# A change to a kernel

A Trainium2 kernel in raw Bass. Each change is traced through the code before it is run; then its result is given, and at the end why.

## The inputs

From the reference program:

~~~python
D_MODEL = 1024
BATCH = 1
SEQ = 256
DEPTH = 1
DEC_BATCH = 1
DEC_SEQ = 1024
PAST_LEN = 128
GLA_HEADS = 4
GLA_DK = D_MODEL // 8
GLA_DV = D_MODEL // 4
GLA_QK_W = GLA_HEADS * GLA_DK
GLA_V_W = GLA_HEADS * GLA_DV
GLA_RANK = 16
GLA_TAU = 16.0
GLA_CHUNK = 64
DILATED_GROUPS = ((128, 1), (512, 4), (2048, 16))
N_GROUPS = len(DILATED_GROUPS)
ATT_HEADS = 4
ATT_HD = 128
ATT_W = N_GROUPS * ATT_HEADS * ATT_HD
ATT_OUT_W = ATT_HEADS * ATT_HD
ATT_QBLOCK = 64
NEG_INF = -1e30
D_FF = 4 * D_MODEL
PLE_DIM = 256
RMS_EPS = 1e-6
IN_SIZES = (GLA_QK_W, GLA_QK_W, GLA_V_W, GLA_V_W, GLA_RANK, GLA_RANK,
            ATT_W, ATT_W, ATT_W, D_MODEL, D_MODEL)
D_IN = sum(IN_SIZES)
kernel_name = "hybrid_gla_dilated_attn_encoder"
_drawn_inputs = setup_inputs
def setup_inputs(seed: int = 0) -> dict:
    key = jax.random.key(seed)
    ks = jax.random.split(key, 24)
    f32 = jnp.float32
    def nrm(k, shape, scale):
        return jax.random.normal(k, shape, f32) * scale
    def gain(k, shape):
        return 1.0 + 0.05 * jax.random.normal(k, shape, f32)
    return {
        "x_prompt": nrm(ks[0], (BATCH, SEQ, D_MODEL), 1.0),
        "x_sample": nrm(ks[1], (DEC_BATCH, DEC_SEQ, D_MODEL), 1.0),
        "p_prompt": nrm(ks[2], (DEPTH, BATCH, SEQ, PLE_DIM), 1.0),
        "p_sample": nrm(ks[3], (DEPTH, DEC_BATCH, DEC_SEQ, PLE_DIM), 1.0),
        "norm_mix_g": gain(ks[4], (D_MODEL,)),
        "w_in": nrm(ks[5], (D_MODEL, D_IN), D_MODEL ** -0.5),
        "gla_wa2_f": nrm(ks[6], (GLA_RANK, GLA_QK_W), GLA_RANK ** -0.5),
        "gla_ba_f": nrm(ks[7], (GLA_QK_W,), 0.1),
        "gla_wa2_b": nrm(ks[8], (GLA_RANK, GLA_QK_W), GLA_RANK ** -0.5),
        "gla_ba_b": nrm(ks[9], (GLA_QK_W,), 0.1),
        "gla_norm_g": gain(ks[10], (GLA_DV,)),
        "attn_qnorm_g": gain(ks[11], (N_GROUPS, ATT_HD)),
        "attn_knorm_g": gain(ks[12], (N_GROUPS, ATT_HD)),
        "w_branch_a": nrm(ks[13], (GLA_V_W, D_MODEL), GLA_V_W ** -0.5),
        "w_branch_b": nrm(ks[14], (ATT_OUT_W, D_MODEL), ATT_OUT_W ** -0.5),
        "w_out": nrm(ks[15], (D_MODEL, D_MODEL), D_MODEL ** -0.5),
        "norm_mlp_g": gain(ks[16], (D_MODEL,)),
        "w_mlp1": nrm(ks[17], (D_MODEL, D_FF), D_MODEL ** -0.5),
        "w_mlp2": nrm(ks[18], (D_FF, D_MODEL), D_FF ** -0.5),
        "norm_ple_g": gain(ks[19], (D_MODEL,)),
        "w_ple_gate": nrm(ks[20], (D_MODEL, D_MODEL), D_MODEL ** -0.5),
        "w_ple_proj": nrm(ks[21], (PLE_DIM, D_MODEL), PLE_DIM ** -0.5),
    }
def setup_inputs(seed=0):
    import zlib
    import numpy as np
    out = dict(_drawn_inputs(seed))
    spreads = {}
    factors = {'gla_ba_f': 5.698,
     'gla_ba_b': 5.756,
     'gla_norm_g': 3.433,
     'attn_qnorm_g': 8.0,
     'attn_knorm_g': 8.0,
     'norm_ple_g': 26.935}
    for name, (base, spread) in spreads.items():
        noise = np.random.default_rng([zlib.crc32(name.encode()), seed]).standard_normal(out[name].shape)
        drawn = base * np.exp(spread * noise) if base else spread * noise
        out[name] = __import__('jax').numpy.asarray(drawn.astype(out[name].dtype))
    for name, factor in factors.items():
        out[name] = (out[name] * factor).astype(out[name].dtype)
    return out
~~~

## The kernel

This version passes the check below. Parts that the changes do not touch are left out, as marked.

~~~python
from contextlib import ExitStack
import concourse.bass as bass
from concourse import mybir
ALU = mybir.AluOpType
ACT = mybir.ActivationFunctionType
F32 = mybir.dt.float32
FR = mybir.dt.float32r
U8 = mybir.dt.uint8
I32 = mybir.dt.int32
P = 128
MAP_BYTES = 212736
EPS = 1e-6
MASKED = 1e32
class Chain:
    def __init__(self):
        self.n, self.base = 0, 0
    def value(self):
        self.n += 1
        return self.base + self.n + 1
    def enter(self, i, per):
        self.before, self.per, self.n = self.n, per, 0
        self.base = self.base + self.before + i * per
    def leave(self, times, start):
        assert self.n == self.per, (self.n, self.per)
        self.base, self.n = start + times * self.per, 0
def encoder(nc, a, out_p, out_s):
    D = a["x_sample"].shape[2]
    TS, TP = a["x_sample"].shape[1], a["x_prompt"].shape[1]
    T = TS + TP
    KT = D // P
    NT = T // P
    H = 4
    DK, DV = 128, 256
    RANK = a["gla_wa2_f"].shape[0]
    CHUNKS = [(0, 512), (512, 512), (1024, 256)]
    FF = a["w_mlp1"].shape[1]
    PLE = a["p_sample"].shape[3]
    BLK = NT
    C_GQ = 0
    C_GK = C_GQ + H * DK
    C_GV = C_GK + H * DK
    C_GG = C_GV + H * DV
    C_LR = C_GG + H * DV
    C_AQ = C_LR + 2 * RANK
    C_AK = C_AQ + 3 * H * P
    C_AV = C_AK + 3 * H * P
    C_GATE = C_AV + 3 * H * P
    SLOTS = 18
    N_HEAD = 1
    N_REST = N_HEAD + H * SLOTS
    REST = 2 * KT - 3 * H
    N_C1 = N_REST + REST
    N_C2 = N_C1 + 2 * KT
    N_D = N_C2 + KT
    ROUNDS = FF // (2 * P)
    N_E = N_D + 4 * ROUNDS
    def slab_chunks(n):
        return 3 * n
    with ExitStack() as ctx:
        first = {}
        def sem(name, start=1):
            s = ctx.enter_context(nc.semaphore(name))
            first[s] = start
            return s
        base = (nc.sbuf_base + 31) // 32 * 32
        ctx.enter_context(nc.sbuf_tensor("whole_map", [P, MAP_BYTES // 4], F32))
        ROW = T * 4
        O_HLO = KT * ROW
        O_WHI = 2 * KT * ROW
        O_WLO = O_WHI + 8192
        O_RAW = O_WLO + 8192
        O_WORK = O_RAW + 4096
        O_SMALL = O_WORK + 18 * ROW
        def at(name, shape, dt, off):
            return nc.alloc_sbuf_tensor_at(name, shape, dt, offset=base + off)
# ... lines 76 to 82 left out
        ar = work[:, 6:18, :]
# ... lines 84 to 94 left out
        def small(name, shape, dt=F32):
            size = 1
            for s in shape[1:]:
                size *= s
            size *= 1 if dt == U8 else 4
            t = at(name, shape, dt, pos[0])
            pos[0] += (size + 31) // 32 * 32
            return t
# ... lines 103 to 109 left out
        state = at("state", [P, 2, 2, DV], F32, shared + 3072)
# ... lines 111 to 128 left out
        ebl = small("ebl", [P, 2, T // 64])
# ... lines 130 to 143 left out
        bank = [ctx.enter_context(nc.psum_tensor(f"bank{i}", [P, 512], F32)) for i in range(8)]
        def dram(name, shape):
            return nc.dram_tensor(name, shape, F32, kind="Internal").ap()
# ... lines 147 to 172 left out
        pool_own, dve_own, act_own = sem("pool_own"), sem("dve_own"), sem("act_own")
        sp_passed, pool_passed, act_passed, dve_passed = (
            sem("sp_passed"), sem("pool_passed"), sem("act_passed"), sem("dve_passed"))
# ... lines 176 to 188 left out
        scores_done, max_done, exp_done = sem("scores_done"), sem("max_done"), sem("exp_done")
        prt_done, prt_read, pv_done, o_read = sem("prt_done"), sem("prt_read"), sem("pv_done"), sem("o_read")
        stt_done, stt_read, stat_stored = sem("stt_done"), sem("stt_read"), sem("stat_stored", 16)
        cst_loaded, cexp_in, cexp_out, cw_ready = sem("cst_loaded", 0), sem("cexp_in"), sem("cexp_out"), sem("cw_ready")
        cw_stored, wb_loaded, ob_ready, ob_stored = sem("cw_stored", 16), sem("wb_loaded", 0), sem("ob_ready"), sem("ob_stored", 0)
        gate_stored = sem("gate_stored", 16)
        rest_stored = sem("rest_stored", 0)
        carry_ready = sem("carry_ready")
        head_loaded = sem("head_loaded", 0)
        lr_done, y_read, prep_a, prep_d = sem("lr_done"), sem("y_read"), sem("prep_a"), sem("prep_d")
        tile_ready = sem("tile_ready")
        gvt_done, gvn_ready = sem("gvt_done"), sem("gvn_ready")
        pre_done, kdn_ready, a_ready = sem("pre_done"), sem("kdn_ready"), sem("a_ready")
        u_done, s_ready, o_done, go_copied, go_added = (
            sem("u_done"), sem("s_ready"), sem("o_done"), sem("go_copied"), sem("go_added"))
        osq_sum, osq_ready, oss_done, gate_ready, head_done, oa_stored = (
            sem("osq_sum"), sem("osq_ready"), sem("oss_done"), sem("gate_ready"), sem("head_done"), sem("oa_stored", 16))
        ob_loaded, oa_loaded = sem("ob_loaded", 0), sem("oa_loaded", 0)
        c_high, c_low = sem("c_high"), sem("c_low")
        g_loaded, g_sig = sem("g_loaded", 0), sem("g_sig")
# ... lines 209 to 218 left out
        def seqs(row):
            return row[:, 0:TS], row[:, TS:T]
        def queries(row, g, b):
            s, p = seqs(row)
            if g == 0:
                return s[:, P * b:P * b + P] if b < 8 else p[:, P * (b - 8):P * (b - 7)]
            if g == 1:
                if b < 8:
                    return s.rearrange("p (l r) -> p r l", r=4)[:, b % 4, P * (b // 4):P * (b // 4) + P]
                return p.rearrange("p (l r) -> p r l", r=4)[:, 2 * (b - 8):2 * (b - 7), :]
            if b < 8:
                return s.rearrange("p (l r) -> p r l", r=16)[:, 2 * b:2 * b + 2, :]
            return p.rearrange("p (l r) -> p r l", r=16)[:, 8 * (b - 8):8 * (b - 7), :]
        def window(g, b):
            if g == 0:
                ln, l0 = (TS, P * b) if b < 8 else (TP, P * (b - 8))
            elif g == 1 and b < 8:
                ln, l0 = TS // 4, P * (b // 4)
            else:
                return None
            return l0, max(0, l0 - 64), min(ln, l0 + 192), ln
        def block_at(g, b):
            return TS // 4 * (b % 4) + P * (b // 4) if g == 1 and b < 8 else P * b
        def keys(row, g, b):
            w = window(g, b)
            if w is None:
                return row[:, P * b:P * b + P]
            seq = (0 if b < 8 else TS) if g == 0 else TS // 4 * (b % 4)
            return row[:, seq + w[1]:seq + w[2]]
        def by_residue(row, g, c):
            dil = (1, 4, 16)[g]
            s, p = seqs(row)
            if c == 2:
                return p.rearrange("p (r l) -> p r l", r=dil)
            n = 512 // dil
            return s.rearrange("p (r l) -> p r l", r=dil)[:, :, c * n:c * n + n]
        def value_tile(g, m):
            if g == 0 and m in (0, 8):
                s0, s1 = (0, TS) if m == 0 else (TS, T)
            elif g == 1 and m < 8 and m % 2 == 0:
                s0, s1 = TS // 4 * (m // 2), TS // 4 * (m // 2 + 1)
            elif g == 0:
                return [(P * m - 64, P * m + 64)]
            elif g == 1 and m < 8:
                return [(TS // 4 * (m // 2) + 64, TS // 4 * (m // 2) + 192)]
            else:
                return [(P * m, P * m + P)]
            return [(s1 - P, s1), (s0, s0 + 64)]
# ... lines 267 to 282 left out
        def like(flat, shaped):
            if len(shaped.shape) == 3:
                return flat.rearrange("p (j l) -> p j l", j=shaped.shape[1])
            return flat
        def x_row(e):
            return work[:, 17, :] if e else x_next[:]
        WB = (6, 7, 9)
        carry = ar[:, 8, :].rearrange("p (c l) -> p c l", l=64)
        keyvals = work[:, 12:14, :].rearrange("p a t -> p (a t)").rearrange("p (n v) -> p n v", v=DV)
        k_cross = ar[:, 10, :].rearrange("p (d t l) -> p d t l", d=2, l=64)
        q_second = ar[:, 11, :].rearrange("p (d t l) -> p d t l", d=2, l=64)
        o_gla = ar[:, 8:10, :]
        T_BLOCK, BSTEP = 6, 4
        T_STAT = T_BLOCK + BSTEP * BLK
        T_LR = (268, 287)
        T_DECAY = (277, 316)
        T_QK = (281, 324)
        T_CW = 272
        T_COMBINE = 292
        T_VT = 310
        T_GLA, GSTEP = 345, 6
        T_OUT = T_GLA + GSTEP * NT
        X_TILES = [(t0 // P, (t0 + tw) // P) for t0, tw in CHUNKS]
        REST_ROWS = (16, 17, 0, 1)
        Z_OF = [0, 1, 2, 3, 4, 5, 0, 1, 2, 3, 4, 5, 0, 1, 2, 3, 4, 5]
        ctx.enter_context(nc.allow_non_contiguous_dma(reason="small vectors and softmax statistics"))
        block = ctx.enter_context(nc.Block())
        @block.sync
        def _(sp):
            def load(n, src, width=1024, first=False):
                if not first:
                    sp.wait_ge(w_split, n + 1)
                    sp.sem_inc(sp_passed, 1)
                sp.dma_start(w_raw[:, 0:width].rearrange("p (k n) -> p k n", n=src.shape[2]), src).then_inc(w_loaded, 16)
# ... lines 317 to 346 left out
        def _(pool):
# ... lines 348 to 426 left out
            def store_gate(n, zrow, rows, stored):
                pool.wait_ge(evac, slab_chunks(n + 1) + 1)
                pool.sem_inc(pool_passed, 1)
                pool.dma_start(gate_d[rows, :], work[:, zrow, :]).then_inc(stored, 16)
# ... lines 431 to 452 left out
            with pool.Fori(0, H) as h:
# ... lines 454 to 461 left out
                pool.sem_inc(pool_passed, 1)
                nc.gpsimd.memset(ar[:, 8, :], 1.0).then_inc(pool_own, 1)
                pool.wait_ge(pool_own, own.value())
                pool.sem_inc(pool_passed, 1)
                nc.gpsimd.memset(carry[:, :, 0:1], 0.0).then_inc(carry_ready, 1)
                for g in range(3):
                    store_stats(h, g)
                pool.wait_ge(stat_stored, 16 * 12 * (h + 1) + 16)
                pool.sem_inc(pool_passed, 1)
                pool.dma_start(cst[:], stat_d.rearrange("m g (p j) -> p (m g) j", j=NT)).then_inc(cst_loaded, 16)
                pool.wait_ge(prep_d, 8 * h + 3)
                pool.sem_inc(pool_passed, 1)
                nc.gpsimd.memset(carry[:, :, 0:1], 1.0).then_inc(pool_own, 1)
                pool.wait_ge(pool_own, own.value())
                pool.sem_inc(pool_passed, 1)
                nc.gpsimd.memset(carry[:, :, 63:64], 0.0).then_inc(carry_ready, 1)
                pool.wait_ge(cw_ready, h + 2)
                pool.sem_inc(pool_passed, 1)
                pool.dma_start(wgt_d.rearrange("g (p j) -> p g j", j=NT), cw[:, 0:3, :]).then_inc(cw_stored, 16)
                pool.wait_ge(cw_stored, 16 * (h + 1) + 16)
                pool.sem_inc(pool_passed, 1)
                for g in range(3):
                    pool.dma_start(ar[:, WB[g], :], wgt_d[g, :].partition_broadcast(P)).then_inc(wb_loaded, 16)
                pool.wait_ge(ob_ready, h + 2)
                pool.sem_inc(pool_passed, 1)
                pool.dma_start(ob_d[bass.ds(h * P, P), :], ar[:, 3, :]).then_inc(ob_stored, 16)
                for j in range(3):
                    store_gate(N_HEAD + h * SLOTS + 15 + j, Z_OF[15 + j], bass.ds(h * (3 * P) + j * P, P), gate_stored)
                pool.wait_ge(head_done, h + 2)
                pool.sem_inc(pool_passed, 1)
                for v in range(2):
                    pool.dma_start(oa_d[bass.ds(h * DV + v * P, P), :], ar[:, 8 + v, :]).then_inc(oa_stored, 16)
            own.leave(H, start)
# ... lines 495 to 509 left out
            def load_x(j, e):
                if isinstance(j, int):
                    if e:
                        pool.wait_ge(m_done, 3 * KT + 1)
                        pool.sem_inc(pool_passed, 1)
                else:
                    pool.wait_ge(mm_done, slab_chunks(N_C2 - 1 + e) + 6 * j + 1)
                    pool.sem_inc(pool_passed, 1)
                dst = x_row(e).rearrange("p (n d) -> p n d", d=P)
                cols = bass.ds(j * (2 * P) + e * P, P)
                pool.dma_start(dst[:, 0:TS // P, :], x_s.rearrange("(n p) d -> p n d", p=P)[:, :, cols]).then_inc(xn_loaded[e], 16)
                pool.dma_start(dst[:, TS // P:NT, :], x_p.rearrange("(n p) d -> p n d", p=P)[:, :, cols]).then_inc(xn_loaded[e], 16)
# ... lines 522 to 549 left out
        def _(pe):
            def ready(n, c):
                if c == 0:
                    pe.wait_ge(w_split, n + 2)
                pe.wait_ge(evac, slab_chunks(n - 1) + c + 2)
            def steps(slot, c, k0, k1, kt, hi, lo, out=None, first=True, column=lambda k: k):
                t0, tw = CHUNKS[c]
                out = bank[c][:, 0:tw] if out is None else out
                for k in range(k0, k1):
                    w0 = column(k) * P
                    wh, wl = w_hi[:, slot, w0:w0 + P], w_lo[:, slot, w0:w0 + P]
                    rh, rl = hi[:, k, t0:t0 + tw], lo[:, k, t0:t0 + tw]
                    nc.tensor.matmul(out, wh, rh, start=first and k == 0, stop=False, skip_group_check=True)
                    nc.tensor.matmul(out, wh, rl, start=False, stop=False, skip_group_check=True)
                    mm = nc.tensor.matmul(out, wl, rh, start=False, stop=k == kt - 1, skip_group_check=True)
                return mm
            def whole(n, slot, kt, hi, lo, inputs=None):
                for c in range(3):
                    ready(n, c)
                    if inputs is not None:
                        inputs(c)
                    steps(slot, c, 0, kt, kt, hi, lo).then_inc(mm_done, 1)
            def transposed_x(c):
                for k in range(KT):
                    q = c * KT + k
                    if k == 0:
                        pe.wait_ge(x_norm, X_TILES[c][1])
                    if q >= 5:
                        pe.wait_ge(x_low, q - 4)
                    for i, t in enumerate(range(*X_TILES[c])):
                        mm = nc.tensor.transpose(bank[3 + q % 5][:, i * P:i * P + P], x_in[:, t, k * P:k * P + P],
                                                 ident[:])
                    mm.then_inc(x_tr, 1)
            def low_rank(c):
                pe.wait_ge(x_low, (c + 1) * KT)
                if c == 0:
                    pe.wait_ge(w_split, 2)
                steps(0, c, 0, KT, KT, act_hi, act_lo).then_inc(mm_done, 1)
# ... lines 588 to 596 left out
            def unit_steps(h, g, tau):
                u = 3 * h + g
                kz, qz, vz = (z[:, (3 * (g % 2)) + i, :] for i in range(3))
                if tau in (-22, -12):
                    e = int(tau == -12)
                    pe.wait_ge(sq_low, 2 * u + e + 2)
                    if e == 0:
                        if g == 0:
                            pe.wait_ge(head_done, h + 1)
                        pe.wait_ge(stt_read, u + 1)
                        pe.wait_ge(max_done, 10 * u + 1)
                    else:
                        pe.wait_ge(ln_done, 2 * u + 2)
                    for c, (t0, tw) in enumerate(CHUNKS):
                        nc.tensor.matmul(bank[(3, 4, 7)[c]][:, 0:tw], ones_r[:], sq_hi[:, e, t0:t0 + tw],
                                         start=True, stop=False)
                        mm = nc.tensor.matmul(bank[(3, 4, 7)[c]][:, 0:tw], ones_r[:], sq_lo[:, t0:t0 + tw],
                                              start=False, stop=True)
                    mm.then_inc(ss_done, 1)
                if tau in (3, 4, 8):
                    i = (3, 4, 8).index(tau)
                    if i == 0:
                        pe.wait_ge(evac, slab_chunks(N_HEAD + 3 * g + 3) + h * (3 * SLOTS) + 1)
                        pe.wait_ge(prt_read, 10 * u + 1)
                    elif i == 1:
                        pe.wait_ge(o_read, 10 * u + 1)
                    else:
                        pe.wait_ge(vn_ready, 3 * u + 2)
                    for m in range(4 * i, min(4 * i + 4, BLK)):
                        for c0, c1 in value_tile(g, m):
# ... lines 627 to 630 left out
                if at_ == 0 and 0 <= b < BLK:
                    if b == 0:
                        pe.wait_ge(qk_ready, 2 * u + 3)
                    if b >= 2:
                        pe.wait_ge(max_done, 10 * u + b)
                    kk = keys(kz, g, b)
                    w = window(g, b)
# ... lines 638 to 641 left out
                if at_ == 1 and 1 <= b <= BLK:
                    b -= 1
                    pe.wait_ge(exp_done, 10 * u + b + 2)
                    if b == 0:
                        pe.wait_ge(vn_ready, 3 * u + 4)
                    else:
                        pe.wait_ge(prt_read, 10 * u + b + 1)
                    for i, (m, p0, p1, c0) in enumerate(pieces(g, b)):
                        mm = nc.tensor.transpose(bank[5][:, i * P:i * P + P], pr[:, b % 2, c0:c0 + P], ident[:])
                    mm.then_inc(prt_done, 1)
                b, at_ = divmod(tau - T_BLOCK - 8, BSTEP)
                if at_ == 0 and 0 <= b < BLK:
# ... lines 654 to 664 left out
            def gla_steps(h, tick):
# ... lines 666 to 717 left out
                j, at_ = divmod(tick - T_GLA, GSTEP)
                if not 0 <= j < NT:
                    return
                jb = NT - 1 - j
                if at_ == 0:
                    pe.wait_ge(kdn_ready, 10 * h + j + 2)
                    if j == 0:
                        pe.wait_ge(gvn_ready, 5 * h + 6)
                        pe.wait_ge(y_read, 2 * h + 3)
                    else:
                        pe.wait_ge(s_ready, 20 * h + 2 * j + 1)
                    for d, tile in ((0, j), (1, jb)):
                        nc.tensor.matmul(bank[4 + d][:, 0:DV], kdn[:, j % 2, d, :], keyvals[:, tile, :],
                                         start=True, stop=True).then_inc(u_done, 1)
                if at_ == 1:
                    pe.wait_ge(a_ready, 10 * h + j + 2)
                    if 1 <= j <= 5:
                        pe.wait_ge(go_copied, 10 * h + 2 * j + 1)
                    elif j > 5:
# ... lines 737 to 772 left out
            def column_sums(row, first, last):
                for c, (t0, tw) in enumerate(CHUNKS):
                    mm = nc.tensor.matmul(bank[3 + c][:, 0:tw], ones[:], work[:, row, t0:t0 + tw],
                                          start=first, stop=last, skip_group_check=True)
                return mm
# ... lines 778 to 810 left out
                def transposed_p(i0, i1):
                    for i in range(i0, i1):
                        if i >= 2:
                            pe.wait_ge(p_low, i)
                        for q in range(4):
                            e, m = divmod(4 * i + q, NT)
                            mm = nc.tensor.transpose(bank[6 + i % 2][:, q * P:q * P + P],
                                                     work[:, 12 + e, m * P:m * P + P], ident[:])
                        mm.then_inc(p_tr, 1)
# ... lines 820 to 827 left out
            def transposed_y(j):
                for c, (t0, tw) in enumerate(CHUNKS):
                    pe.wait_ge(y_ready, 3 * j + c + 2)
                    for q in range(tw // P):
                        mm = nc.tensor.transpose(bank[5 + c][:, q * P:q * P + P],
                                                 work[:, 17, t0 + q * P:t0 + q * P + P], ident[:])
                    mm.then_inc(yt_done, 1)
            def gate_tile(j, first):
                n = N_E + 2 * j
                for c in range(3):
                    ready(n, c)
                    pe.wait_ge(n_low, 24 + 8 * c + 9)
                    steps(N_E % 2, c, 0, KT, KT, act_hi, act_lo).then_inc(mm_done, 1)
                    if c == 0 and not first:
                        pe.wait_ge(yt_read, 3 * j - 2)
                        transposed_y(j - 1)
                if first:
                    squares_and_p()
                whole(n + 1, (N_E + 1) % 2, 2, u_hi, u_lo, lambda c: pe.wait_ge(p_low, 6))
# ... lines 847 to 853 left out
        def _(act):
            A = nc.scalar.activation
            own = Chain()
            def split_high(n, slot, width=1024):
                act.wait_ge(w_loaded, 16 * n + 32)
                act.wait_ge(mm_done, slab_chunks(n - 1) + 1)
                A(w_hi[:, slot, 0:width], w_raw[:, 0:width], ACT.Copy).then_inc(w_high, 1)
            def chunk_done(n, c):
                act.wait_ge(mm_done, slab_chunks(n) + c + 2)
            def vector(dst, name):
                act.dma_start(dst[:], a[name].rearrange("(k p) -> p k", p=P)).then_inc(const_dma, 16)
# ... lines 865 to 869 left out
            def squares(t):
                act.wait_ge(x_loaded[t], 16)
                if t:
                    act.wait_ge(x_sumsq, t)
                A(x_sq[:], x_in[:, t, :], ACT.Square, accum_out=ssx[:, t:t + 1]).then_inc(x_sumsq, 1)
            def x_highs(c):
                t0, tw = CHUNKS[c]
                for k in range(KT):
                    q = c * KT + k
                    act.wait_ge(x_tr, q + 1)
                    A(act_hi[:, k, t0:t0 + tw], bank[3 + q % 5][:, 0:tw], ACT.Copy, scale=g_mix[:, k:k + 1]
                      ).then_inc(x_high, 1)
# ... lines 882 to 943 left out
            def gla_steps(h, tick):
# ... lines 945 to 947 left out
                if tick - 2 in T_LR:
                    d = T_LR.index(tick - 2)
                    act.wait_ge(lr_done, 2 * h + d + 2)
                    if d == 1:
                        act.wait_ge(prep_a, 6 * h + 4)
                        act.wait_ge(prep_d, 8 * h + 5)
                    for c, (t0, tw) in enumerate(CHUNKS):
                        ins = A(ar[:, 10, t0:t0 + tw], bank[(3, 4, 7)[c]][:, 0:tw], ACT.Identity, bias=ba[:, d:d + 1])
                    ins.then_inc(y_read, 1)
                if tick - 4 in T_LR:
                    d = T_LR.index(tick - 4)
                    act.wait_ge(prep_d, 8 * h + 4 * d + 2)
                    A(ar[:, 11, :], ar[:, 11, :], ACT.Exp).then_inc(act_own, 1)
                    act.wait_ge(act_own, own.value())
                    A(ar[:, 11, :], ar[:, 11, :], ACT.Ln, bias=ones[:, 0:1]).then_inc(prep_a, 1)
                if tick in T_DECAY:
                    d = T_DECAY.index(tick)
                    act.wait_ge(prep_d, 8 * h + 4 * d + 3)
                    if d == 0:
                        act.wait_ge(pv_done, 30 * h + 31)
                        act.wait_ge(qk_ready, 6 * h + 7)
                    else:
                        act.wait_ge(ob_stored, 16 * h + 16)
                        act.wait_ge(ob_ready, h + 2)
                    r = 3 * d
                    A(ar[:, r, :], ar[:, 11, :], ACT.Exp, scale=1.0 / 16).then_inc(act_own, 1)
                    act.wait_ge(act_own, own.value())
                    A(ar[:, r + 1, :], ar[:, 11, :], ACT.Exp, scale=-1.0 / 16).then_inc(prep_a, 1)
                    last = ar[:, 11, :].rearrange("p (c l) -> p c l", l=64)[:, :, 63 * (1 - d)]
                    A(ebl[:, d, :], last, ACT.Exp, scale=1.0 / 16).then_inc(act_own, 1)
                    act.wait_ge(act_own, own.value())
                    act.wait_ge(prep_d, 8 * h + 4 * d + 4)
                    A(ar[:, r + 2, :], ar[:, 10, :], ACT.Exp, scale=1.0 / 16).then_inc(prep_a, 1)
                def decayed(j):
                    act.wait_ge(pre_done, 10 * h + j + 2)
                    if j >= 2:
                        act.wait_ge(u_done, 20 * h + 2 * j - 1)
                    A(kdn[:, j % 2, :, :], bank[3][:, 2 * P:4 * P].rearrange("p (d s) -> p d s", d=2), ACT.Copy
                      ).then_inc(kdn_ready, 1)
                if tick == T_OUT:
                    act.wait_ge(go_added, 10 * h + 11)
                    for v in range(2):
                        A(ar[:, 10 + v, :], o_gla[:, v, :], ACT.Square).then_inc(osq_ready, 1)
# ... lines 991 to 1005 left out
                if 0 <= j < 5 and at_ == 0:
                    if j == 0:
                        act.wait_ge(prep_d, 8 * h + 9)
                    for d, tile in ((0, j), (1, NT - 1 - j)):
                        act.wait_ge(o_done, 20 * h + 2 * j + d + 2)
                        A(o_gla[:, :, tile * P:tile * P + P], bank[6 + d][:, 0:DV].rearrange("p (v t) -> p v t", v=2),
                          ACT.Copy).then_inc(go_copied, 1)
            start = own.base + own.n
            with act.Fori(0, H) as h:
# ... lines 1015 to 1090 left out
            def norm_rows(gain):
                for c, (t0, tw) in enumerate(CHUNKS):
                    for k in range(KT):
                        A(act_hi[:, k, t0:t0 + tw], xres[:, k, t0:t0 + tw], ACT.Copy, scale=gain[:, k:k + 1]
                          ).then_inc(n_high, 1)
# ... lines 1096 to 1122 left out
            def p_high_part(i0, i1):
                for i in range(i0, i1):
                    act.wait_ge(p_tr, i + 2)
                    A(u_hi[:].rearrange("p a t -> p (a t)")[:, 512 * i:512 * i + 512], bank[6 + i % 2][:], ACT.Copy
                      ).then_inc(p_high, 1)
# ... lines 1128 to 1135 left out
            def y_out(j):
                act.wait_ge(y_stored, 32 * j + 16)
                for c, (t0, tw) in enumerate(CHUNKS):
                    act.wait_ge(yt_done, 3 * j + c + 2)
                    A(work[:, 16, t0:t0 + tw], bank[5 + c][:, 0:tw], ACT.Copy).then_inc(yt_read, 1)
            def gate_tile(j, first, last):
                n = N_E + 2 * j
                split_high(n + 1, (N_E + 1) % 2, 256)
                if not first:
                    y_out(j - 1)
                for c, (t0, tw) in enumerate(CHUNKS):
                    act.wait_ge(evac, slab_chunks(n) + c + 2)
                    A(work[:, 17, t0:t0 + tw], work[:, 17, t0:t0 + tw], ACT.Sigmoid).then_inc(pg_sig, 1)
                if not last:
                    split_high(n + 2, N_E % 2)
# ... lines 1151 to 1156 left out
        def _(dve):
            v_ = nc.vector
            own = Chain()
            def split_low(n, slot, width=1024):
                dve.wait_ge(w_high, n + 2)
                v_.tensor_tensor(w_lo[:, slot, 0:width], w_raw[:, 0:width], w_hi[:, slot, 0:width].bitcast(F32),
                                 ALU.subtract).then_inc(w_split, 1)
            def chunk_done(n, c):
                dve.wait_ge(mm_done, slab_chunks(n) + c + 2)
            v_.memset(w_raw[:], 0.0).then_inc(w_zero, 1)
            def normed_x(c):
                dve.wait_ge(x_r, c + 1)
                for t in range(*X_TILES[c]):
                    v_.tensor_scalar(x_in[:, t, :], x_in[:, t, :], rx[:, t:t + 1], None, ALU.mult).then_inc(x_norm, 1)
            def x_lows(c):
                t0, tw = CHUNKS[c]
                for k in range(KT):
                    q = c * KT + k
                    dve.wait_ge(x_high, q + 1)
                    v_.scalar_tensor_tensor(out=act_lo[:, k, t0:t0 + tw], in0=bank[3 + q % 5][:, 0:tw],
                                            scalar=g_mix[:, k:k + 1], in1=act_hi[:, k, t0:t0 + tw].bitcast(F32),
                                            op0=ALU.mult, op1=ALU.subtract).then_inc(x_low, 1)
            normed_x(0)
            dve.wait_ge(primed, 1)
# ... lines 1181 to 1184 left out
            dve.wait_ge(const_dma, 96)
            v_.tensor_scalar(g_k[:], g_k[:], -(P ** -0.5), None, ALU.mult).then_inc(const_dve, 1)
            split_low(0, 0)
            normed_x(1)
# ... lines 1189 to 1194 left out
            def unit_steps(h, g, tau):
# ... lines 1196 to 1200 left out
                    dve.wait_ge(ss_done, 2 * u + e + 1)
                    v_.tensor_tensor(sq_lo[:], ar[:, 11, :], sq_hi[:, e, :].bitcast(F32), ALU.subtract).then_inc(sq_low, 1)
                if tau == -6:
                    dve.wait_ge(max_done, 10 * u + 1)
                    v_.tensor_scalar(bias_w[:], dist_w[:], slope[:, g:g + 1], None, ALU.mult).then_inc(dve_own, 1)
                    dve.wait_ge(dve_own, own.value())
                    if g:
                        v_.tensor_scalar(bias_b[:], dist_2[:], slope[:, g:g + 1], None, ALU.mult).then_inc(dve_own, 1)
                        dve.wait_ge(dve_own, own.value())
                if tau in (5, 6, 9):
                    i = (5, 6, 9).index(tau)
                    m0, m1 = 4 * i, min(4 * i + 4, BLK)
                    dve.wait_ge(vt_done, 3 * u + i + 2)
                    if i == 0 and g:
                        dve.wait_ge(pv_done, 10 * u + 1)
                    v_.tensor_copy(ar[:, 2, m0 * P:m1 * P], bank[6 if i == 1 else 5][:, 0:(m1 - m0) * P]
                                   ).then_inc(vn_ready, 1)
                if tau == -3:
                    for e, (zz, gain) in enumerate(((kz, g_k), (qz, g_q))):
                        dve.wait_ge(r_ready, 2 * u + e + 2)
                        v_.scalar_tensor_tensor(out=zz, in0=zz, scalar=gain[:, g:g + 1], in1=ar[:, e, :],
                                                op0=ALU.mult, op1=ALU.mult).then_inc(qk_ready, 1)
                b, at_ = divmod(tau - T_BLOCK - 1, BSTEP)
                if at_ == 0 and 0 <= b < BLK:
                    if g == 2 and b == 8:
                        dve.wait_ge(max_done, 10 * u + b + 1)
                        v_.tensor_scalar(bias_b[:], dist_8[:], slope[:, g:g + 1], None, ALU.mult).then_inc(dve_own, 1)
                        dve.wait_ge(dve_own, own.value())
                    dve.wait_ge(scores_done, 10 * u + b + 2)
                    if b == 0:
                        dve.wait_ge(stt_done, u + 1)
                        dve.wait_ge(prt_done, 10 * u + 1)
                    if b >= 2:
                        dve.wait_ge(prt_done, 10 * u + b)
                    w = window(g, b)
                    if w is None:
# ... lines 1237 to 1242 left out
                    v_.tensor_tensor_reduce(out=pr[:, b % 2, 0:nk], in0=bank[3 + b % 2][:, 0:nk], in1=bias, scale=1.0,
                                            scalar=3e38, op0=ALU.add, op1=ALU.min, accum_out=st[:, b:b + 1]
                                            ).then_inc(max_done, 1)
                b, at_ = divmod(tau - T_BLOCK - 10, BSTEP)
                if at_ == 0 and 0 <= b < BLK:
# ... lines 1248 to 1254 left out
            def gla_steps(h, tick):
# ... lines 1256 to 1286 left out
                if tick - 3 in T_LR:
# ... lines 1288 to 1291 left out
                    v_.scalar_tensor_tensor(out=ar[:, 11, :], in0=ar[:, 10, :], scalar=-1.0, in1=ar[:, 10, :],
                                            op0=ALU.mult, op1=ALU.min).then_inc(prep_d, 1)
                if tick - 6 in T_LR:
                    d = T_LR.index(tick - 6)
# ... lines 1296 to 1301 left out
                    v_.tensor_tensor_scan(ar[:, 11, way], ar[:, 8, way], ar[:, 10, way], 0.0, ALU.mult, ALU.add
                                          ).then_inc(prep_d, 1)
                    dve.wait_ge(prep_d, 8 * h + 4 * d + 3)
                    b = ar[:, 11, :].rearrange("p (c l) -> p c l", l=64)
                    e = 63 * (1 - d)
                    v_.tensor_tensor(ar[:, 10, :].rearrange("p (c l) -> p c l", l=64),
                                     b[:, :, e:e + 1].broadcast_to([P, T // 64, 64]), b, ALU.subtract).then_inc(prep_d, 1)
                if tick in T_QK:
                    d = T_QK.index(tick)
                    dve.wait_ge(prep_a, 6 * h + 3 * d + 3)
                    v_.tensor_tensor(ar[:, 3 * d, :], ar[:, 3 * d, :], z[:, 4, :], ALU.mult).then_inc(dve_own, 1)
                    dve.wait_ge(dve_own, own.value())
                    v_.tensor_tensor(ar[:, 3 * d + 1, :], ar[:, 3 * d + 1, :], z[:, 3, :], ALU.mult).then_inc(dve_own, 1)
                    dve.wait_ge(dve_own, own.value())
                    dve.wait_ge(prep_a, 6 * h + 3 * d + 4)
                    last = v_.tensor_tensor(ar[:, 3 * d + 2, :], ar[:, 3 * d + 2, :], z[:, 3, :], ALU.mult)
                    last.then_inc(prep_d, 1)
                if tick == T_QK[1] + 1:
                    dve.wait_ge(prep_d, 8 * h + 9)
                    for e in range(2):
                        kd, qe = (ar[:, 3 * e + i, :].rearrange("p (t c l) -> p t c l", c=2, l=64) for i in (2, 0))
                        decay = ebl[:, e, :].rearrange("p (t c) -> p t c", c=2)
                        v_.tensor_copy(k_cross[:, e, :, :], kd[:, :, e, :]).then_inc(dve_own, 1)
                        dve.wait_ge(dve_own, own.value())
                        v_.tensor_tensor(kd[:, :, e, :], kd[:, :, e, :],
                                         decay[:, :, 1 - e:2 - e].broadcast_to([P, NT, 64]), ALU.mult).then_inc(dve_own, 1)
                        dve.wait_ge(dve_own, own.value())
                        v_.tensor_tensor(q_second[:, e, :, :], qe[:, :, 1 - e, :],
                                         decay[:, :, e:e + 1].broadcast_to([P, NT, 64]), ALU.mult).then_inc(dve_own, 1)
                        dve.wait_ge(dve_own, own.value())
                    both = ebl[:].rearrange("p d (t c) -> p d t c", c=2)
                    v_.tensor_tensor(ebt[:], both[:, :, :, 0], both[:, :, :, 1], ALU.mult).then_inc(tile_ready, 1)
                if tick == T_COMBINE + 3:
                    dve.wait_ge(prt_read, 30 * h + 31)
                    v_.memset(state[:], 0.0).then_inc(dve_own, 1)
                    dve.wait_ge(dve_own, own.value())
                def masked(j):
                    dve.wait_ge(kdn_ready, 10 * h + j + 2)
                    v_.tensor_copy(amat[:, j % 2, :], bank[3][:, 0:P]).then_inc(dve_own, 1)
                    dve.wait_ge(dve_own, own.value())
                    dve.sem_inc(dve_passed, 1)
                    v_.copy_predicated(amat[:, j % 2, :], mask_b[:], bank[3][:, P:2 * P]).then_inc(a_ready, 1)
                if tick == T_OUT + 3:
                    dve.wait_ge(osq_ready, 2 * h + 3)
                    v_.tensor_tensor(ar[:, 10, :], ar[:, 10, :], ar[:, 11, :], ALU.add).then_inc(osq_sum, 1)
# ... lines 1347 to 1351 left out
                if tick == T_OUT + 6:
                    for v in range(2):
                        dve.wait_ge(gate_ready, 3 * h + v + 2)
                        v_.tensor_tensor(ar[:, v, :], ar[:, v, :], z[:, 1 + v, :], ALU.mult).then_inc(dve_own, 1)
                        dve.wait_ge(dve_own, own.value())
                        v_.scalar_tensor_tensor(out=ar[:, v, :], in0=o_gla[:, v, :], scalar=g_gla[:, v:v + 1],
                                                in1=ar[:, v, :], op0=ALU.mult, op1=ALU.mult).then_inc(dve_own, 1)
                        dve.wait_ge(dve_own, own.value())
                if tick == T_OUT + 12:
                    dve.wait_ge(gate_ready, 3 * h + 4)
                    v_.tensor_tensor(o_gla[:, 0, :], ar[:, 0, :], ar[:, 10, :], ALU.mult).then_inc(dve_own, 1)
                    dve.wait_ge(dve_own, own.value())
                    v_.tensor_tensor(o_gla[:, 1, :], ar[:, 1, :], ar[:, 10, :], ALU.mult).then_inc(head_done, 1)
                if tick == T_GLA - 2:
                    masked(0)
                j, at_ = divmod(tick - T_GLA, GSTEP)
                if 0 <= j < NT:
                    if at_ == 1:
                        for d in range(2):
                            dve.wait_ge(u_done, 20 * h + 2 * j + d + 2)
                            if j:
                                dve.wait_ge(o_done, 20 * h + 2 * j + 1)
                                dve.wait_ge(s_ready, 20 * h + 2 * j + 1)
                            tile = j if d == 0 else NT - 1 - j
                            after, before = state[:, d, 1 - j % 2, :], state[:, d, j % 2, :]
                            if (d, j) in ((0, TS // P - 1), (1, TP // P - 1)):
                                ins = v_.memset(after, 0.0)
                            else:
                                ins = v_.scalar_tensor_tensor(out=after, in0=before, scalar=ebt[:, d, tile:tile + 1],
                                                              in1=bank[4 + d][:, 0:DV], op0=ALU.mult, op1=ALU.add)
# ... lines 1382 to 1386 left out
                    for d, tile in ((0, j), (1, NT - 1 - j)):
                        dve.wait_ge(o_done, 20 * h + 2 * j + d + 2)
                        if j == 5:
                            dve.wait_ge(go_copied, 10 * h + 11)
                        o = o_gla[:, :, tile * P:tile * P + P]
                        v_.tensor_tensor(o, bank[6 + d][:, 0:DV].rearrange("p (v t) -> p v t", v=2), o, ALU.add
                                         ).then_inc(go_added, 1)
            start = own.base + own.n
            with dve.Fori(0, H) as h:
                own.enter(h, 45)
                dve.wait_ge(head_done, h + 1)
                v_.tensor_copy(slope[:], slopes[:, bass.ds(3 * h, 3)]).then_inc(dve_own, 1)
                dve.wait_ge(dve_own, own.value())
                for tick in range(24 * SLOTS):
                    t, r = divmod(tick, 24)
                    if r == 2:
                        split_low(N_HEAD + t + 1 + h * SLOTS, (N_HEAD + t + 1) % 2)
                    for g in range(3):
                        unit_steps(h, g, tick - 24 * (3 + 3 * g))
# ... lines 1406 to 1421 left out
            def merged_low(c, k):
                t0, tw = CHUNKS[c]
                dve.wait_ge(m_high, c * KT + k + 2)
                v_.tensor_tensor(act_lo[:, k, t0:t0 + tw], merged[:, k, t0:t0 + tw],
                                 act_hi[:, k, t0:t0 + tw].bitcast(F32), ALU.subtract).then_inc(m_low, 1)
# ... lines 1427 to 1457 left out
            def norm_rows(gain, before):
                for c, (t0, tw) in enumerate(CHUNKS):
                    for k in range(KT):
                        dve.wait_ge(n_high, before + c * KT + k + 2)
                        v_.scalar_tensor_tensor(out=act_lo[:, k, t0:t0 + tw], in0=xres[:, k, t0:t0 + tw],
                                                scalar=gain[:, k:k + 1], in1=act_hi[:, k, t0:t0 + tw].bitcast(F32),
                                                op0=ALU.mult, op1=ALU.subtract).then_inc(n_low, 1)
# ... lines 1465 to 1520 left out
_INS = ["x_prompt", "x_sample", "p_prompt", "p_sample", "norm_mix_g", "w_in", "gla_wa2_f", "gla_ba_f", "gla_wa2_b",
        "gla_ba_b", "gla_norm_g", "attn_qnorm_g", "attn_knorm_g", "w_branch_a", "w_branch_b", "w_out", "norm_mlp_g",
        "w_mlp1", "w_mlp2", "norm_ple_g", "w_ple_gate", "w_ple_proj"]
def kernel(**inputs):
# ... lines 1525 to 1530 left out
    for name in _INS:
        x = _np.ascontiguousarray(inputs[name])
        arrays[f"in_{name}_dram"] = x
        aps[name] = nc.dram_tensor(f"in_{name}_dram", x.shape, _mybir.dt.from_np(x.dtype), kind="ExternalInput").ap()
    outs = []
    for name in ("x_prompt", "x_sample"):
        outs.append(nc.dram_tensor(f"out_{name}_dram", inputs[name].shape, _mybir.dt.float32, kind="ExternalOutput").ap())
# ... lines 1538 to 1541 left out
~~~

## The check

Each version is built for the chip and then run in the instruction-level simulator with its race detector on. The run must end, and the outputs must be finite and agree with the reference within bounds. A version can fail by a data race, a semaphore race, a deadlock, NaN or inf, wrong values, a read of memory that it has not written, or a refusal by the build. The simulator fills memory that was never written with NaN and refuses most reads of bytes that still belong to an earlier tile.

## Change 1, to the kernel above

~~~diff
--- before.py
+++ after.py
@@ -196,6 +196,8 @@
         carry_ready = sem("carry_ready")
         head_loaded = sem("head_loaded", 0)
         lr_done, y_read, prep_a, prep_d = sem("lr_done"), sem("y_read"), sem("prep_a"), sem("prep_d")
+        cross_ready = sem("cross_ready")
+        state_zero = sem("state_zero")
         tile_ready = sem("tile_ready")
         gvt_done, gvn_ready = sem("gvt_done"), sem("gvn_ready")
         pre_done, kdn_ready, a_ready = sem("pre_done"), sem("kdn_ready"), sem("a_ready")
@@ -297,10 +299,11 @@
         T_LR = (268, 287)
         T_DECAY = (277, 316)
         T_QK = (281, 324)
+        T_SPAN = 334
         T_CW = 272
         T_COMBINE = 292
-        T_VT = 310
-        T_GLA, GSTEP = 345, 6
+        T_VT = 321
+        T_GLA, GSTEP = 348, 6
         T_OUT = T_GLA + GSTEP * NT
         X_TILES = [(t0 // P, (t0 + tw) // P) for t0, tw in CHUNKS]
         REST_ROWS = (16, 17, 0, 1)
@@ -482,6 +485,13 @@
                 pool.sem_inc(pool_passed, 1)
                 for g in range(3):
                     pool.dma_start(ar[:, WB[g], :], wgt_d[g, :].partition_broadcast(P)).then_inc(wb_loaded, 16)
+                pool.wait_ge(prt_read, 30 * h + 31)
+                pool.wait_ge(pv_done, 30 * h + 31)
+                pool.wait_ge(exp_done, 30 * h + 31)
+                pool.wait_ge(prt_done, 30 * h + 31)
+                pool.wait_ge(max_done, 30 * h + 31)
+                pool.sem_inc(pool_passed, 1)
+                nc.gpsimd.memset(state[:], 0.0).then_inc(state_zero, 1)
                 pool.wait_ge(ob_ready, h + 2)
                 pool.sem_inc(pool_passed, 1)
                 pool.dma_start(ob_d[bass.ds(h * P, P), :], ar[:, 3, :]).then_inc(ob_stored, 16)
@@ -613,8 +623,8 @@
                         mm = nc.tensor.matmul(bank[(3, 4, 7)[c]][:, 0:tw], ones_r[:], sq_lo[:, t0:t0 + tw],
                                               start=False, stop=True)
                     mm.then_inc(ss_done, 1)
-                if tau in (3, 4, 8):
-                    i = (3, 4, 8).index(tau)
+                if tau in (4, 5, 9):
+                    i = (4, 5, 9).index(tau)
                     if i == 0:
                         pe.wait_ge(evac, slab_chunks(N_HEAD + 3 * g + 3) + h * (3 * SLOTS) + 1)
                         pe.wait_ge(prt_read, 10 * u + 1)
@@ -978,6 +988,11 @@
                     act.wait_ge(act_own, own.value())
                     act.wait_ge(prep_d, 8 * h + 4 * d + 4)
                     A(ar[:, r + 2, :], ar[:, 10, :], ACT.Exp, scale=1.0 / 16).then_inc(prep_a, 1)
+                if tick == T_SPAN:
+                    act.wait_ge(prep_d, 8 * h + 9)
+                    for e in range(2):
+                        kd = ar[:, 3 * e + 2, :].rearrange("p (t c l) -> p t c l", c=2, l=64)
+                        A(k_cross[:, e, :, :], kd[:, :, e, :], ACT.Copy).then_inc(cross_ready, 1)
                 def decayed(j):
                     act.wait_ge(pre_done, 10 * h + j + 2)
                     if j >= 2:
@@ -1207,8 +1222,8 @@
                     if g:
                         v_.tensor_scalar(bias_b[:], dist_2[:], slope[:, g:g + 1], None, ALU.mult).then_inc(dve_own, 1)
                         dve.wait_ge(dve_own, own.value())
-                if tau in (5, 6, 9):
-                    i = (5, 6, 9).index(tau)
+                if tau in (6, 7, 10):
+                    i = (6, 7, 10).index(tau)
                     m0, m1 = 4 * i, min(4 * i + 4, BLK)
                     dve.wait_ge(vt_done, 3 * u + i + 2)
                     if i == 0 and g:
@@ -1316,25 +1331,23 @@
                     dve.wait_ge(prep_a, 6 * h + 3 * d + 4)
                     last = v_.tensor_tensor(ar[:, 3 * d + 2, :], ar[:, 3 * d + 2, :], z[:, 3, :], ALU.mult)
                     last.then_inc(prep_d, 1)
-                if tick == T_QK[1] + 1:
+                if tick == T_SPAN:
                     dve.wait_ge(prep_d, 8 * h + 9)
                     for e in range(2):
-                        kd, qe = (ar[:, 3 * e + i, :].rearrange("p (t c l) -> p t c l", c=2, l=64) for i in (2, 0))
+                        qe = ar[:, 3 * e, :].rearrange("p (t c l) -> p t c l", c=2, l=64)
                         decay = ebl[:, e, :].rearrange("p (t c) -> p t c", c=2)
-                        v_.tensor_copy(k_cross[:, e, :, :], kd[:, :, e, :]).then_inc(dve_own, 1)
+                        v_.tensor_tensor(q_second[:, e, :, :], qe[:, :, 1 - e, :],
+                                         decay[:, :, e:e + 1].broadcast_to([P, NT, 64]), ALU.mult).then_inc(dve_own, 1)
                         dve.wait_ge(dve_own, own.value())
+                    for e in range(2):
+                        kd = ar[:, 3 * e + 2, :].rearrange("p (t c l) -> p t c l", c=2, l=64)
+                        decay = ebl[:, e, :].rearrange("p (t c) -> p t c", c=2)
+                        dve.wait_ge(cross_ready, 2 * h + e + 2)
                         v_.tensor_tensor(kd[:, :, e, :], kd[:, :, e, :],
                                          decay[:, :, 1 - e:2 - e].broadcast_to([P, NT, 64]), ALU.mult).then_inc(dve_own, 1)
                         dve.wait_ge(dve_own, own.value())
-                        v_.tensor_tensor(q_second[:, e, :, :], qe[:, :, 1 - e, :],
-                                         decay[:, :, e:e + 1].broadcast_to([P, NT, 64]), ALU.mult).then_inc(dve_own, 1)
-                        dve.wait_ge(dve_own, own.value())
                     both = ebl[:].rearrange("p d (t c) -> p d t c", c=2)
                     v_.tensor_tensor(ebt[:], both[:, :, :, 0], both[:, :, :, 1], ALU.mult).then_inc(tile_ready, 1)
-                if tick == T_COMBINE + 3:
-                    dve.wait_ge(prt_read, 30 * h + 31)
-                    v_.memset(state[:], 0.0).then_inc(dve_own, 1)
-                    dve.wait_ge(dve_own, own.value())
                 def masked(j):
                     dve.wait_ge(kdn_ready, 10 * h + j + 2)
                     v_.tensor_copy(amat[:, j % 2, :], bank[3][:, 0:P]).then_inc(dve_own, 1)
@@ -1369,6 +1382,8 @@
                     if at_ == 1:
                         for d in range(2):
                             dve.wait_ge(u_done, 20 * h + 2 * j + d + 2)
+                            if j == 0:
+                                dve.wait_ge(state_zero, h + 2)
                             if j:
                                 dve.wait_ge(o_done, 20 * h + 2 * j + 1)
                                 dve.wait_ge(s_ready, 20 * h + 2 * j + 1)
@@ -1393,7 +1408,7 @@
                                          ).then_inc(go_added, 1)
             start = own.base + own.n
             with dve.Fori(0, H) as h:
-                own.enter(h, 45)
+                own.enter(h, 42)
                 dve.wait_ge(head_done, h + 1)
                 v_.tensor_copy(slope[:], slopes[:, bass.ds(3 * h, 3)]).then_inc(dve_own, 1)
                 dve.wait_ge(dve_own, own.value())
~~~

### Trace

1. The hunks, in order.
   - New semaphores `cross_ready` and `state_zero`, both starting at 1.
   - `T_SPAN = 334` is added, `T_VT` goes 310 to 321, and `T_GLA` goes 345 to 348, so `T_OUT` goes 405 to 408.
   - Pool, after the `wb_loaded` DMAs: five waits at 30h+31, one `pool_passed` increment, then `memset(state[:], 0.0)` with `state_zero`.
   - PE value transposes move from tau 3, 4, 8 to 4, 5, 9 (banks 5, 6, 5).
   - ACT at `T_SPAN`: two copies of one half of `ar[:, 2]` and `ar[:, 5]` into `k_cross` (`ar[:, 10]`), each with `cross_ready`.
   - DVE value copies move from tau 5, 6, 9 to 6, 7, 10.
   - The DVE block at tick 325 moves to 334 without its copies, and its `q_second` products come first.
   - The DVE `memset(state)` at `T_COMBINE + 3` goes, along with its wait on `prt_read`.
   - DVE at j == 0 waits on `state_zero`, and `own.enter` goes 45 to 42.

2. Does the Chain count agree? Two `tensor_copy` increments of `dve_own` leave, and so does one from the memset. The four products keep theirs, so 45 - 3 = 42. The ACT copies and the Pool memset do not touch `act_own` or `pool_own`, so the count of those chains is unchanged.

3. Value transposes.
   - PE tau 4 writes bank 5, and DVE tau 6 waits `vt_done` 3u+2.
   - PE tau 5 writes bank 6, and DVE tau 7 waits 3u+3.
   - PE tau 9 writes bank 5 again after `vn_ready, 3 * u + 2`, that is, after the first copy. DVE tau 10 waits 3u+4.
   - The first probability transpose into bank 5 waits `vn_ready, 3 * u + 4`, so it follows all three copies.
   - For u = 0 the values are 2, 3, 4. For u = 11 they are 35, 36, 37.
   - DVE block 0 at tau 7 comes after the bank 6 copy in program order. It needs PE's scores from tau 6, and PE's tau 6 does not need the tau 7 copy.
   - If the prt step were one tick from tau 10, the third copy would still not depend on it. No cycle shows in the printed lines.

4. `k_cross` on ACT.
   - `prep_d` gains 1 + 2 + 1 per direction, so 8 per head, and 8h+9 means both T_QK groups are complete.
   - Old readers of `ar[:, 10]`: the last is ACT's own `A(ar[:, r + 2, :], ar[:, 10, :]...)`, which raises `prep_a`. DVE waits 6h+7 before the last T_QK product, which raises `prep_d` to 8h+9. The ACT write is therefore behind that read.
   - Sources `ar[:, 2]` and `ar[:, 5]` come from DVE products behind the same `prep_d`.
   - Operands are SBUF to SBUF with 3-D views and the dtype of `ar` on both sides. ScalarE may read and write those.

5. Can DVE scale `kd` before ACT has read it? DVE waits `cross_ready, 2 * h + e + 2`. For h = 0 that is 2 and 3; for h = 3 it is 8 and 9. The start of 1 and two increments per head give exactly those values after each copy. The two halves `kd[:, :, e, :]` lie in different rows, so the e = 1 copy is not disturbed by the e = 0 product.

6. `q_second` first: it reads `ar[:, 0]`, `ar[:, 3]` and `ebl`, none of which the `kd` products write. `ebl` is ordered by the `act_own` wait and then `prep_a`. The last old readers of `ar[:, 11]` are ACT exponentials ahead of `prep_a`. `tile_ready` comes after both `cross_ready` waits, so a PE reader behind `tile_ready` has the ACT copies ordered too.

7. Is there a cycle at tick 334? ACT needs DVE work from tick 324 and DVE needs the ACT copies of 334. ACT's new block has no wait on DVE's new block. The slab steps of those ticks are partly left out.

8. Moved ticks. The last printed step is `T_OUT + 12` = 420, inside 24 * 18 = 432. `z` rows 1 and 2 are read at 414, and their next use is in the following head. The value transposes for GLA start at 321, and their last `gvn_ready` must be issued before PE's tick 348. Their spacing and banks are in left-out lines of `gla_steps`; 27 ticks remain for five steps. PE still tests `gvn_ready, 5 * h + 6` before reading `keyvals`.

9. Pool memset against earlier users of the bytes of `state`. Block 9 of unit 3h+2 raises `max_done`, `exp_done` and `prt_done` to 10(3h+2)+11 = 30h+31, and `prt_read` and `pv_done` end at the same figure. Softmax writers and readers are thus finished. `stat_stored` and `cw_stored` were already awaited higher in the Pool program. These counts are reached without `ob_ready` or `ob_stored`, so Pool is not held by anything that waits for its own later DMA. SBUF is legal for GpSimd.

10. The removed DVE wait on `prt_read` 30h+31: does a later DVE write need it? ACT at `T_DECAY[0]` waits `pv_done, 30 * h + 31`, then raises `prep_a`, which DVE awaits at T_QK[0] = 281. PV of block 9 consumes the copied probabilities, so `prt_read` is implied for later DVE writes such as `amat`.

11. Readers of the zeros. DVE at j = 0 reads `state[:, d, 0, :]` after `state_zero, h + 2`: 2 for h = 0, 5 for h = 3. The write of `state[:, d, 1, :]` is behind the same wait. For j = 1 on, DVE order and `s_ready` carry it.

12. Does PE read `state` at j = 0? At `at_ == 1` the printed wait is `a_ready, 10 * h + 2`, raised by `masked(0)` at tick 346, before DVE awaits `state_zero` at 349. Formerly the zeroing was DVE's own, so `a_ready` followed it. Now that path carries nothing from the Pool memset. The `ob_stored` path starts from a Pool DMA merely issued after the memset, and the Trainium skill's GPSIMD reference says completion gates only what waits on the instruction's semaphore. A PE read of slot 0 at j = 0 would be formally unordered. The matmuls that use `state` are left out, and no printed line shows such a read or excludes it, so this stays open as a risk.

13. Weighing. No printed line yields a certain fault. The riskiest new access is the Pool memset of `state`; its printed reader is closed by `dve.wait_ge(state_zero, h + 2)`, and the ACT copies are closed by `cross_ready`. If something fails, a race between the memset and an unseen PE read at j = 0 would be the likeliest, followed by a tick-order deadlock in the GLA steps. The forecast is a pass.

Verdict before the run: it passes the check (chance of passing: 68 in 100).

### Result

The version failed with a data race.

~~~text
RaceCondition: Single-core race (core 0)
READ(state_69) without proper synchronization with prior op WRITE(state_69) which is Pool instruction #78, but this READ is only synchronized with Pool instructions through #73.
Prior Instruction I-735 :  PL Memset out=[dt.float32@state_69_set:[[1024, 128], [1, 1024]]] mode=Const constant=0  update:S[state_zero]++1
Current Instruction I-2927 :  PE Matmult out=[dt.float32@bank6_set:[[512, 128], [1, 64]]] in=[dt.float32@work_54_set+7680:[[23040, 128], [1, 64]], dt.float32@state_69_set:[[1024, 128], [1, 128]]] start_tensor_calc=False stop_tensor_calc=False tile_size=(128, 128) tile_position=(0, 0) 
~~~

## Trying a fix

Step 12 found this: the message's Pool Memset of `state`, updating `state_zero`, races the PE Matmult into `bank6`, which is synchronized with Pool only through #73 while the Memset is #78. PE needs its own `state_zero` wait; the `j == 0` branch at `at_ == 0` precedes both directions' reads.

~~~diff
--- before.py
+++ after.py
@@ -734,4 +734,5 @@
                     if j == 0:
                         pe.wait_ge(gvn_ready, 5 * h + 6)
+                        pe.wait_ge(state_zero, h + 2)
                         pe.wait_ge(y_read, 2 * h + 3)
                     else:
~~~

PE waits for `state_zero` at `h + 2`, 2 to 5 over the heads, before its first `u_done` matmul, so the zeros are ordered before its reads. Pool reaches the memset on attention and weight counts, apparently without this head's GLA output, so no cycle shows. The next increment follows `prt_done` of the next head, hence PE's wait. The remaining risk is a fault hidden in the moved ticks or left-out lines; a pass is likelier. Chance of passing: 84 in 100.

The patched version passed the check.

The pass confirms that the `state_zero` wait closes the reported race and brings no deadlock; the patched version was not run on a chip. It cures the fault. At `at_ == 0` it also holds back the first `u_done` matmuls, which do not read `state`. "PE needs its own `state_zero` wait" is too strong: a DVE wait before `masked(0)` raises `a_ready` would also carry the order, as would a PE wait at `at_ == 1`.

## Why change 1 failed

Another engine is ordered after a write only through a wait that covers the write's completion, directly or through another engine; of Pool instructions the Trainium skill's GPSIMD reference says that completion gates whatever waits on the instruction's semaphore. Before the change, DVE zeroed `state`, waited for it and later raised `a_ready`, which PE awaits. The architecture page calls unsynchronized access a real hazard. Whether the memset would ever be late on a chip is not run and unclear.

The trace in hindsight. Step 12 found the exact gap and then left it "open as a risk", while step 13 forecast a pass because the "printed reader is closed by `dve.wait_ge(state_zero, h + 2)`".

Step 12 was right that the matmul itself is not printed, but it missed a printed wait that points to the read. At j = 1, DVE writes `after`, which is `state[:, d, 1 - j % 2, :]`, slot 0. First it waits `o_done, 20 * h + 2 * j + 1`, or 20h+3: both increments of j = 0. The printed `u_done` matmuls take `kdn` and `keyvals`, and this DVE step touches banks 4 and 5, not the output banks 6 and 7. The likely purpose of that wait is to protect PE's read of slot 0 for the j = 0 outputs. PE's `s_ready` wait for j > 0 shows less, since it also stands before the `u_done` matmuls that overwrite banks 4 and 5, which the DVE update reads.

Step 11 listed only DVE as reader of the zeros. The counts 42, 30h+31, 8h+9, and 2h+2 and 2h+3 for `cross_ready` hold, and the patched version passed with them unchanged.

To carry over. When an initialising write moves to another engine, list every engine that reads those bytes and check each for a path from the write's own completion. A wait that guards the first overwrite of the buffer can reveal a reader that was previously covered through the old writer's semaphore.
